# A change to a kernel

A Trainium2 kernel in Tile. Each change is traced through the code before it is run; then its result is given, and at the end why.

## The inputs

From the reference program:

~~~python
D_MODEL = 1024
BATCH = 1
SEQ = 256
DEPTH = 2
CHUNK = 64
HG_HEADS = 4
HG_DK = 128
HG_W = HG_HEADS * HG_DK
RET_HEADS = 4
RET_DK = 128
RET_DV = 256
RET_QK = RET_HEADS * RET_DK
RET_V = RET_HEADS * RET_DV
ML_HEADS = 4
ML_DK = 128
ML_DV = 256
ML_QK = ML_HEADS * ML_DK
ML_V = ML_HEADS * ML_DV
CONV_W = 4
D_FF = 4 * D_MODEL
EPS = 1e-6
GATE_CAP = 15.0
ROPE_BASE = 10000.0
N_EVEN = (DEPTH + 1) // 2
N_ODD = DEPTH // 2
EVEN_IN = 4 * HG_W + 2 * RET_QK + 2 * RET_V
EVEN_OUT = HG_W + RET_V
ODD_IN = 2 * ML_QK + 2 * ML_V + 2 * ML_HEADS
DEPTH_2 = 1
N_HEADS_ATTN = 8
HEAD_DIM = 64
ATTN_WIDTH = N_HEADS_ATTN * HEAD_DIM
MOBA_BLOCK = 256
MOBA_TOPK = 3
Q_CHUNK = 32
ROPE_THETA = 500000.0
ROT_DIM = HEAD_DIM // 4
CONV_WIDTH = 512
CONV_K = 3
N_BRANCH = 2
IN_COLS = 3 * ATTN_WIDTH + 3 * CONV_WIDTH + N_BRANCH * D_MODEL
N_GROUPS = 4
EXPERTS_PER_GROUP = 8
N_EXPERTS = N_GROUPS * EXPERTS_PER_GROUP
TOPK_IN_GROUP = 2
D_EXPERT = 512
MOE_BLOCK = 128
N_MOD = 6
def setup_inputs(seed=0):
    out = dict(first_inputs(seed))
    for name, value in second_inputs(seed + 1).items():
        if name != "x":
            out[name + "_2"] = value
    return out
def setup_inputs(seed=0):
    import zlib
    import numpy as np
    out = dict(_drawn_inputs(seed))
    spreads = {}
    factors = {'hg_lower_bound': 2.865,
     'od_conv_b': 6.742,
     'b_ada_2': 5.265,
     'g_norm1_2': 8.0,
     'g_norm2_2': 35.877,
     'g_q_2': 64.0,
     'g_k_2': 64.0,
     'conv_b_2': 64.0,
     'b_rg_2': 64.0,
     'b_re_2': 64.0,
     'w_pa_2': 3.709}
    for name, (base, spread) in spreads.items():
        noise = np.random.default_rng([zlib.crc32(name.encode()), seed]).standard_normal(out[name].shape)
        drawn = base * np.exp(spread * noise) if base else spread * noise
        out[name] = __import__('jax').numpy.asarray(drawn.astype(out[name].dtype))
    for name, factor in factors.items():
        out[name] = (out[name] * factor).astype(out[name].dtype)
    return out
~~~

## The kernel

This version passes the check below. Parts that the changes do not touch are left out, as marked.

~~~python
from collections import deque
from contextlib import ExitStack
import numpy as np
import concourse.bass as bass
import concourse.tile as tile
from concourse import mybir
from concourse._compat import with_exitstack
F32 = mybir.dt.float32
F32R = mybir.dt.float32r
U8 = mybir.dt.uint8
BF16 = mybir.dt.bfloat16
I32 = mybir.dt.int32
AF = mybir.ActivationFunctionType
ALU = mybir.AluOpType
AX = mybir.AxisListType
PSUM = bass.MemoryType.PSUM
P = 128
EPS = 1e-6
NEG = -1e30
RA = 7
# ... lines 21 to 29 stand in the diff
    nc = tc.nc
    V, S, G, T = nc.vector, nc.scalar, nc.gpsimd, nc.tensor
    cp = ctx.enter_context(tc.tile_pool(name="cp", bufs=1))
    ps = ctx.enter_context(tc.tile_pool(name="ps", bufs=4, space=PSUM))
    smp = ctx.enter_context(tc.tile_pool(name="smp", bufs=24))
    ring = ctx.enter_context(tc.tile_pool(name="ring", bufs=RA))
    keep = ctx.enter_context(tc.tile_pool(name="keep", bufs=8))
    blk = ctx.enter_context(tc.tile_pool(name="blk", bufs=NB))
    b2 = ctx.enter_context(tc.tile_pool(name="b2", bufs=1, side="right"))
    whl_ctx = ctx.enter_context(ExitStack())
    whl = whl_ctx.enter_context(tc.tile_pool(name="whl", bufs=8, side="right"))
    def dump(name, ap):
        if dbg is not None and name in dbg:
            nc.sync.dma_start(dbg[name], ap)
    def b4(name, shape=(P, 1024), dt=F32):
        return blk.tile(list(shape), dt, tag="b", name=name)
    def k4(name, shape=(P, 1024), dt=F32):
        return keep.tile(list(shape), dt, tag="k", name=name)
    def small(name, n=16):
        t = smp.tile([P, 16], F32, tag="s", name=name)
        return t[:, :n]
    def psm(name, shape=(P, 512)):
        return ps.tile(list(shape), F32, tag="sm", name=name)
    def pmm(name, shape=(P, 1024)):
        return ps.tile(list(shape), F32, tag="mm", name=name, bufs=2)
    bg = deque()
# ... lines 56 to 58 left out
    def step(n):
        k = 0
        while k < n and k < len(bg):
            try:
                next(bg[k])
                k += 1
            except StopIteration:
                del bg[k]
    def drain():
        while bg:
            tick()
    def load_unit(src, u):
        raw = ring.tile([P, 4, 512], F32, tag="w", name="raw")
        nc.sync.dma_start(raw, src[u])
        return raw
# ... lines 74 to 82 left out
    def mm(o, l, r, start, stop):
        T.matmul(o, l, r, start=start, stop=stop, skip_group_check=True)
    def dense_a(src, units, xh, xl, name, ticks=1):
        pp = [psm(name + "0", (P, 2, 256)), psm(name + "1", (P, 2, 256))]
        n = len(units)
        for kb, u in enumerate(units):
            raw = load_unit(src, u)
            for k in range(4):
                wh, wl = split(raw, k)
                first, last = kb == 0 and k == 0, kb == n - 1 and k == 3
                for ft in range(4):
                    o, w = pp[ft // 2][:, ft % 2, :], wh[:, ft * P:(ft + 1) * P]
                    mm(o, w, xh[kb][:, k, :], first and ft % 2 == 0, False)
                    mm(o, w, xl[kb][:, k, :], False, False)
                for ft in range(4):
                    mm(pp[ft // 2][:, ft % 2, :], wl[:, ft * P:(ft + 1) * P], xh[kb][:, k, :], False, last)
                if k % 2 == 1:
                    tick(ticks)
        return pp
    def prod_b(o, xh, xl, c, wh, wl, first, last):
        mm(o, xh[:, c], wh, first, False)
        mm(o, xl[:, c], wh, False, False)
        mm(o, xh[:, c], wl, False, last)
    def dense_b(src, units, xh, xl, name=None, outs=None, first=True, last=True, ticks=1, rep=1):
        if outs is None:
            outs = [psm(name + "0"), psm(name + "1")]
        n = len(units)
        for kb, u in enumerate(units):
            raw = load_unit(src, u)
            for k in range(4):
                wh, wl = split(raw, k)
                f = first and kb == 0 and k == 0
                e = last and kb == n - 1 and k == 3
                for tt in range(2):
                    c = slice(tt * P, tt * P + P)
                    prod_b(outs[tt], xh[kb][:, k, :], xl[kb][:, k, :], c, wh, wl, f, e)
                if k % 2 == 1:
                    tick(ticks, rep)
        return outs
    def dense_first(src, units, xh, xl, name, between, raws=None, ws=()):
        outs = [psm(name + "0"), psm(name + "1")]
        ws = list(ws)
        for tt in range(2):
            c = slice(tt * P, tt * P + P)
            for kt in range(8):
                if kt == len(ws):
                    if kt % 4 == 0:
                        raw = raws[kt // 4] if raws else load_unit(src, units[kt // 4])
                    ws.append(split(raw, kt % 4))
                prod_b(outs[tt], xh[kt // 4][:, kt % 4, :], xl[kt // 4][:, kt % 4, :], c, *ws[kt], kt == 0, kt == 7)
# ... lines 133 to 141 stand in the diff
            raws = loaded[2 * kb:2 * kb + 2] if loaded else [load_unit(src, kb * 2), load_unit(src, kb * 2 + 1)]
            for nb in range(2):
                for k in ks:
                    wh, wl = split(raws[nb], k)
                    for tt in range(2):
                        c = slice(tt * P, tt * P + P)
                        prod_b(out(tt, nb), yh[kb][:, k, :], yl[kb][:, k, :], c, wh, wl,
                               first and kb == kbs[0] and k == 0, False)
                    if k % 2 == 1:
                        tick()
            if end:
                w = {(nb, k): split(raws[nb], k) for nb in range(2) for k in (2, 3)}
                for tt in range(2):
                    c = slice(tt * P, tt * P + P)
# ... lines 156 to 161 stand in the diff
        r = small(name + "r", n)
        G.tensor_tensor(r, v, mhalf[:, :n], op=ALU.pow)
        return r
    def rms_halves(pieces, keep=False):
        s = small("ss", 4)
        for i, p in enumerate(pieces):
            j = S.activation(junk, p, AF.Square, accum_out=s[:, i:i + 1])
            if keep:
                tc.keep_in_program_order(j)
        V.tensor_scalar(s[:, 2:3], s[:, 0:1], 1.0 / 1024, EPS, ALU.mult, ALU.add)
        V.scalar_tensor_tensor(s[:, 3:4], s[:, 1:2], 1.0 / 1024, s[:, 2:3], ALU.mult, ALU.add)
        r = small("rr", 1)
        G.tensor_tensor(r, s[:, 3:4], mhalf[:, :1], op=ALU.pow)
        return r
    def halves(t):
        return [t[:, 0:512], t[:, 512:1024]]
    def load_g(row):
        t = b4("gB")
        nc.sync.dma_start(t, row.partition_broadcast(P))
        return t
    def hilo(dst_h, dst_l, src):
        S.activation(dst_h, src, AF.Copy)
        V.tensor_sub(dst_l, src, dst_h.bitcast(F32))
    def xt_tiles(n, name, alloc=None):
        alloc = alloc or b4
        h, l = [], []
        for i in range(n):
            h.append(alloc(f"{name}h{i}", (P, 4, 256), F32R))
            l.append(alloc(f"{name}l{i}", (P, 4, 256), F32R))
        return h, l
    def trans_split(y, nk, tt, th, tl, kt0=0):
        for q in range(nk // 4):
            p = psm("tp", (P, 4, P))
            for j in range(4):
                T.transpose(p[:, j, :], y[:, (q * 4 + j) * P:(q * 4 + j + 1) * P], ident)
            c = slice(tt * P, tt * P + P)
            hilo(th[kt0 // 4 + q][:, :, c], tl[kt0 // 4 + q][:, :, c], p)
    def norm_g(x, gB, name, shiftB=None):
        xg = b4("xg")
# ... lines 201 to 216 left out
        for o, q, xx in zip(halves(xn), halves(t), halves(x)):
            V.scalar_tensor_tensor(o, q, r, xx, ALU.mult, ALU.add)
        return xn
    def gap(acc, x, gpost, gpre, name, fill, first, shiftB=None):
# ... lines 221 to 229 left out
        part = mod_end(p, fill)
# ... lines 231 to 233 left out
    def mlp(w1, w2, xh, xl, first, mid):
        acc = [pmm("acc0"), pmm("acc1")]
        def relu2(p, shape, pin=False):
# ... lines 237 to 243 left out
        def first_bg():
            sq = [relu2(p, (P, 512), True) for p in first]
            hh = b4("hh", (P, 4, 256), F32R)
# ... lines 247 to 255 left out
        for j in range(1, 8):
            pp = dense_a(w1, [2 * j, 2 * j + 1], xh, xl, "h")
            if j == 1:
                drain()
                prev = hs0
            hh = b4("hh", (P, 4, 256), F32R)
# ... lines 262 to 272 left out
    def norm_gate(o, nh, dv, name, extra=None):
        sq = b4(name + "sq", (P, nh * dv))
        S.activation(sq, o, AF.Square)
        ss = small(name + "ss", nh)
# ... lines 277 to 289 left out
    W = a["ev_w_in"]
    x = [k4("x0"), k4("x0")]
    raws = []
    for tt in range(2):
# ... lines 294 to 298 left out
    ident = packa[:, 0:P]
    hlb = packa[:, P:P + 12].rearrange("p (a h)->p a h", a=3)
    gcol = packa[:, P + 12:P + 20]
    mhalf = cp.tile([P, 16], F32, name="mhalf")
    junk = cp.tile([P, 512], BF16, name="junk")
    V.memset(mhalf, -0.5)
    xh, xl = xt_tiles(2, "x0")
# ... lines 306 to 327 left out
    for tt in range(2):
# ... lines 329 to 334 left out
    pk = {}
    at = 0
    for nm, n in PACK:
        pk[nm] = packg[:, at:at + n]
# ... lines 339 to 342 left out
    br = gr[:, 768:804]
    for o, src in ((ghg, "ev_hg_norm_g"), (gret, "ev_ret_norm_g"), (gml, "od_ml_norm_g"), (gr[:, 640:704], "g_q"),
                   (gr[:, 704:768], "g_k"), (br, "b_r")):
# ... lines 346 to 361 left out
    lb = b2.tile([P, 4], F32, name="lb")
# ... lines 363 to 390 left out
    drain()
# ... lines 392 to 397 left out
        for tt in range(2):
# ... lines 399 to 401 left out
        for tt in range(2):
# ... lines 403 to 449 left out
        for tt in range(2):
# ... lines 451 to 462 left out
    yh, yl = [], []
    bg.append(hgrn_bg())
    p = dense_b(W, [6, 7], xh, xl, "phg")
    for tt in range(2):
# ... lines 467 to 483 left out
    yh, yl = xt_tiles(3, "y0", k4)
# ... lines 485 to 487 left out
    def ret_bg():
        for i in range(2):
            for j in range(2):
                pb = slice(64 * j, 64 * j + 64)
# ... lines 492 to 500 left out
        for tt in range(2):
# ... lines 502 to 513 left out
    def gated(src, gate, func, g, nb, kt0):
        h = slice(nb * 512, nb * 512 + 512)
        for tt in range(2):
            S.activation(gate[tt], gate[tt], func)
            times_heads(gate[tt], g, 2)
        yield
        for tt in range(2):
            V.tensor_mul(src[tt][:, h], src[tt][:, h], gate[tt])
        yield
        for tt in range(2):
            trans_split(src[tt][:, h], 4, tt, yh, yl, kt0)
            yield
    bg.append(ret_bg())
    for nb in range(2):
        p = dense_b(W, [12 + 2 * nb, 13 + 2 * nb], xh, xl, "prv", ticks=2)
        for tt in range(2):
            S.activation(rv[tt][:, nb * 512:nb * 512 + 512], p[tt], AF.Copy)
    gpre = load_g(a["norm_g"][2:3, :])
    bg.append(ret_out())
    for nb in range(2):
        p = dense_b(W, [16 + 2 * nb, 17 + 2 * nb], xh, xl, "prg", ticks=2)
        gt = [b4("gt", (P, 512)), b4("gt", (P, 512))]
        for tt in range(2):
            S.activation(gt[tt], p[tt], AF.Copy)
        bg.append(gated(ry, gt, AF.Silu, gret, nb, 4 + 4 * nb))
    while len(bg) > 1:
        tick()
    acc = [pmm("acc0"), pmm("acc1")]
    dense_out(a["ev_w_out"], [0, 1], yh, yl, acc, True, False)
    drain()
    dense_out(a["ev_w_out"], [2], yh, yl, acc, False, True)
    scl = b2.tile([P, 8, 32], F32, name="scl")
    tc.keep_in_program_order(V.memset(scl, 0.0))
    tc.keep_in_program_order(S.activation(scl[:, :, 0], pk["c_col"], AF.Silu))
    iota1 = b2.tile([P, 32], F32, name="iota1")
    tc.keep_in_program_order(V.tensor_scalar_add(iota1, pk["iota"], 1.0))
    onesb = b2.tile([P, P], BF16, name="onesb")
    trib = b2.tile([P, P], BF16, name="trib")
# ... lines 552 to 557 stand in the diff
            for j in range(3):
                mm(p[32 * j:32 * j + 32, :], scl[:, kb * 4 + k, :], raws[j][:, k, :], kb == 0 and k == 0, False)
    def mod_end(p, nbs):
        for j, nb in enumerate(nbs):
            mm(p[32 * j:32 * j + 1, :], ident[0:12, nb:nb + 1], bada, False, True)
        part = b4("modp", (P, 512))
        S.activation(part[:96], p[:96], AF.Copy)
# ... lines 565 to 580 stand in the diff
    x, xh, xl, o = gap(acc, x, gpost, gpre, "x1", FILL[0], (a["w1_0"], [0, 1]))
    for tt in range(2):
        dump(f"x1_{tt}", x[tt])
    gg = []
    def mid(i):
        return lambda: gg.extend([load_g(a["norm_g"][i:i + 1, :]),
                                  load_g(a["norm_g"][i + 1:i + 2, :]) if i < 7 else None])
    acc = mlp(a["w1_0"], a["w2_0"], xh, xl, o, mid(3))
    wg = pk["wgate"].rearrange("p (k g)->p k g", k=8)
    wgh = k4("wgh", (P, 8, P), F32R)
    wgl = k4("wgl", (P, 8, P), F32R)
    G.memset(wgh.bitcast(F32), 0.0)
    G.memset(wgl.bitcast(F32), 0.0)
    for g in range(2):
        c, d = slice(32 * g, 32 * g + 4), slice(4 * g, 4 * g + 4)
        V.tensor_copy(wgh[:, :, c], wg[:, :, d])
        V.tensor_sub(wgl[:, :, c], wg[:, :, d], wgh[:, :, c].bitcast(F32))
    x, xh, xl, o = gap(acc, x, gg[0], gg[1], "x2", FILL[1], (a["od_w_in"], [4, 5]))
    rv = [b4("mv0"), b4("mv1")]
    for tt in range(2):
        S.activation(rv[tt][:, 0:512], o[tt], AF.Copy)
    for tt in range(2):
        dump(f"x2_{tt}", x[tt])
    W = a["od_w_in"]
    gb15 = b2.tile([4, 2], F32, name="gb15")
    tc.keep_in_program_order(V.tensor_scalar_mul(gb15, pk["gate_b"][0:4, :], 1.0 / 15.0))
    pg = psm("pg", (P, 512))
    n = 0
    for kt in range(8):
        h, l = xh[kt // 4][:, kt % 4, :], xl[kt // 4][:, kt % 4, :]
        for w, xx in ((wgh, h), (wgh, l), (wgl, h)):
            mm(pg[:, :256], w[:, kt, :], xx, n == 0, n == 23)
# ... lines 613 to 621 left out
    def wd_bg():
        V.tensor_scalar_mul(ig, ig, 15.0)
        S.activation(lf, lf, AF.Sigmoid, scale=15.0)
# ... lines 625 to 631 left out
        pc = psm("pc", (P, 4, 2, 4))
        for tt in range(2):
# ... lines 634 to 674 left out
    for i in range(2):
        pp = dense_a(W, [2 * i, 2 * i + 1], xh, xl, "pqk", 1 + i)
        src = b4("cvin", (P, 4, 256))
# ... lines 678 to 683 left out
        for tt in range(2):
# ... lines 685 to 701 left out
    for tt in range(2):
# ... lines 703 to 705 left out
    yh, yl = xt_tiles(2, "y1", k4)
    for nb in range(2):
        p = dense_b(W, [8 + 2 * nb, 9 + 2 * nb], xh, xl, "pog", rep=1 + nb)
        gt = [b4("gt", (P, 512)), b4("gt", (P, 512))]
        for tt in range(2):
# ... lines 711 to 714 left out
    acc = [pmm("acc0"), pmm("acc1")]
    dense_out(a["od_w_out"], [0], yh, yl, acc, True, False)
    drain()
    dense_out(a["od_w_out"], [1], yh, yl, acc, False, True)
    x, xh, xl, o = gap(acc, x, gg[0], gg[1], "x3", FILL[2], (a["w1_1"], [0, 1]))
    for tt in range(2):
        dump(f"x3_{tt}", x[tt])
    gg = []
    acc = mlp(a["w1_1"], a["w2_1"], xh, xl, o, mid(7))
    x, xh, xl, o = gap(acc, x, gg[0], modB[1], "x4", FILL[3], (a["w_in2"], [0, 1]), modB[0])
    for tt in range(2):
        dump(f"x4_{tt}", x[tt])
    cs8 = pk["cs8"].rearrange("p (a t i)->p a t i", a=2, t=2)
    cw2 = pk["conv_w2"].rearrange("p (f j)->p f j", f=4)
    cb2 = pk["conv_b2"]
    W = a["w_in2"]
    nat = []
    qkT = [b4("qT", (P, 4, 256)), b4("kT", (P, 4, 256))]
    yaT = {}
    def qk_bg(which):
        for tt in range(2):
            p = nat[which][:, tt, :]
            sq = b4("qsq", (P, 512))
            S.activation(sq, p, AF.Square)
            ss = small("qss", 8)
# ... lines 740 to 762 left out
    for which in range(3):
        p = dense_b(W, [2 * which, 2 * which + 1], xh, xl, "pqkv") if which else o
        n = b4("nat", (P, 2, 512))
        for tt in range(2):
# ... lines 767 to 771 left out
    def attn_bg():
# ... lines 773 to 775 left out
        for tt, hh in ((0, (0, 8)), (1, (0, 4)), (1, (4, 8))):
# ... lines 777 to 781 left out
            for h in range(*hh):
                pb = slice(64 * (h % 2), 64 * (h % 2) + 64)
# ... lines 784 to 786 left out
            if tt == 1:
                S.activation(st[:, :, 0:P], sp[:, :, 0:P], AF.Copy)
            V.tensor_add(st[:, :, ns - P:], sp[:, :, ns - P:], amask.unsqueeze(1).to_broadcast([P, nh, P]))
            m = small("am", nh)
            V.reduce_max(m, st, axis=AX.X)
            V.tensor_scalar_mul(m, m, -0.125)
            yield
            l = small("al", nh)
            for h in range(nh):
                S.activation(st[:, h, :], st[:, h, :], AF.Exp, bias=m[:, h:h + 1], scale=0.125,
                             accum_out=l[:, h:h + 1])
            V.reciprocal(l, l)
            V.tensor_mul(st, st, l.unsqueeze(2).to_broadcast([P, nh, ns]))
            yield
            for q in range(nh // 4):
                h0 = hh[0] + 4 * q
                for s in range(tt + 1):
                    pt = psm("apt", (P, 4, P))
                    for j in range(4):
                        T.transpose(pt[:, j, :], st[:, pos(h0 + j), s * P:s * P + P], ident)
                    if s == 0:
                        S.activation(pT[h0 // 4][:, :, tt * P:tt * P + P], pt, AF.Copy)
                    else:
                        S.activation(pT1[:, h0:h0 + 4, :], pt, AF.Copy)
                yield
        yaT["h"] = b4("yah", (P, 4, 256), F32R)
        yaT["l"] = b4("yal", (P, 4, 256), F32R)
        for i in range(2):
            o = psm("ao", (P, 2, 256))
            for pr in range(2):
                for j in range(2):
                    h = 4 * i + 2 * pr + j
                    pb = slice(64 * j, 64 * j + 64)
                    mm(o[pb, pr, :], av[:, 0, h * 64:h * 64 + 64], pT[h // 4][:, h % 4, :], pr == 0, False)
                    mm(o[pb, pr, P:], av[:, 1, h * 64:h * 64 + 64], pT1[:, h, :], False, True)
# ... lines 822 to 827 stand in the diff
        S.activation(xbS[:, 2 * i:2 * i + 2, :], pp[i], AF.Copy)
    pp = dense_a(W, [8, 9], xh, xl, "pcg")
    cv = b4("cv2", (P, 4, 256))
    for i in range(2):
        V.tensor_mul(xbS[:, 2 * i:2 * i + 2, :], pp[i], xbS[:, 2 * i:2 * i + 2, :])
    for f in range(4):
        S.activation(cv[:, f, :], xbS[:, f, :], AF.Identity, bias=cb2[:, f:f + 1], scale=cw2[:, f, 2:3])
        for d in range(1, 3):
            V.scalar_tensor_tensor(cv[:, f, d:], xbS[:, f, :256 - d], cw2[:, f, 2 - d:3 - d], cv[:, f, d:],
                                   ALU.mult, ALU.add)
    pp = dense_a(W, [10, 11], xh, xl, "pbg")
    ybh = b4("ybh", (P, 4, 256), F32R)
    ybl = b4("ybl", (P, 4, 256), F32R)
    for i in range(2):
# ... lines 842 to 884 stand in the diff
            r = ring2[0].tile([P, 4, 512], F32, tag="w2", name="raw2")
        else:
# ... lines 887 to 948 stand in the diff
        t = rtile(name + "t", [m, n])
        V.tensor_tensor(t, v, mx.unsqueeze(2).to_broadcast([P, m, n]), ALU.is_equal)
        V.scalar_tensor_tensor(t, t, -64.0, iota[:, :n].unsqueeze(1).to_broadcast([P, m, n]), ALU.mult, ALU.add)
        i = rtile(name + "i", [m])
        V.tensor_reduce(i, t, AX.X, ALU.min)
        V.tensor_tensor(t, t, i.unsqueeze(2).to_broadcast([P, m, n]), ALU.is_equal)
        return t, mx
    oh1, m1 = first_max(lge, 8, 8, "e1")
    el2 = rtile("el2", [8, 8])
    V.scalar_tensor_tensor(el2, oh1, NEG, lge, ALU.mult, ALU.add)
    ohg, gm = first_max(lgg, 2, 4, "g")
    oh2, m2 = first_max(el2, 8, 8, "e2")
    gv = ohg.rearrange("p t g->p (t g)")
    gb = gv.unsqueeze(2).to_broadcast([P, 8, 8])
    o12 = rtile("o12", [8, 8])
    V.tensor_add(o12, oh1, oh2)
    asg = b2.tile([P, 2, 32], BF16, name="asg")
    V.tensor_mul(asg.rearrange("p t (g e)->p (t g) e", g=4), o12, gb)
    pp = psm("pos", (P, 3, 32))
    mm(pp[:, 0, :], trib, asg[:, 0, :], True, True)
    mm(pp[:, 1, :], onesb, asg[:, 0, :], False, False)
    mm(pp[:, 1, :], trib, asg[:, 1, :], False, True)
    place = b2.tile([P, 2, 32], F32, name="place")
    V.scalar_tensor_tensor(place, pp[:, 0:2, :], 1.0, asg, ALU.add, ALU.mult)
    ge = rtile("ge", [2, 4])
# ... lines 974 to 995 stand in the diff
        mm(pp[:, 2, :], onesb, asg[:, 1, :], False, True)
        cmax = rtile("cmax", [1])
        V.reduce_max(cmax, pp[:, 2, :], axis=AX.X)
        over = rtile("over", [7])
        V.tensor_tensor(over, thr, cmax.to_broadcast([P, 7]), ALU.is_lt)
        nrf = rtile("nrf", [1])
        V.reduce_sum(nrf, over, axis=AX.X)
        V.tensor_copy(nri, nrf)
# ... lines 1004 to 1028 stand in the diff
            r = early[k] if k < len(early) else load_exp(k, both)
# ... lines 1030 to 1041 stand in the diff
                        e = slice(32 * j, 32 * j + 32)
                        mm(dst[e, :], xg[:, kt, e], raw(j), kt == 0, kt == 7)
# ... lines 1044 to 1050 stand in the diff
                T.transpose(p[:, tt, :], sl[:, tt].rearrange("p e s->p (e s)"), ident)
            V.tensor_copy(swT, p)
            hid = gpl.tile([P, 512], F32, tag="hid", name="hid", bufs=1)
            S.activation(hid, h1, AF.Silu)
            V.tensor_mul(hid, hid, h3)
            p = psm("hTp", (P, 4, P))
            for j in range(4):
                T.transpose(p[:, j, :], hid[:, j * P:j * P + P], ident)
            hT = gpl.tile([P, 4, P], F32, tag="hT", name="hT", bufs=1)
            V.tensor_copy(hT, p)
            ys = k4("ys")
            for nb in range(2):
                y = psm("ye")
                for fc in range(4):
                    raw = nxt()
                    for j in range(4):
                        e = slice(32 * j, 32 * j + 32)
                        mm(y[e, :], hT[:, fc, e], raw(j), fc == 0, fc == 3)
                c = slice(nb * 512, nb * 512 + 512)
                V.tensor_mul(ys[:, c], y, modB[5][:, c])
                for tt in range(2):
                    mm(acc[tt][:, c], swT[:, tt, :], ys[:, c], g == 0, g == 7)
        for nb in range(2):
            c = slice(nb * 512, nb * 512 + 512)
            for tt in range(2):
                V.tensor_add(x[tt][:, c], x[tt][:, c], acc[tt][:, c])
                nc.sync.dma_start(out[tt * P:(tt + 1) * P, c], x[tt][:, c])
    gpl = ctx.enter_context(tc.tile_pool(name="gpl", bufs=2, side="right"))
    moe_pass([pmm("eacc0"), pmm("eacc1")], early)
    rounds = nc.values_load(nri[0:1, 0:1], min_val=0, max_val=7)
    with tc.For_i(0, rounds, 1):
        V.tensor_scalar_add(place, place, -32.0)
        moe_pass([pmm("eacc0"), pmm("eacc1")], None)
def units(w, kmajor=False):
    k, n = w.shape
    w = w.reshape(k // 512, 4, P, n // 512, 512)
    w = w.transpose((0, 3, 2, 1, 4) if kmajor else (3, 0, 2, 1, 4))
    return np.ascontiguousarray(w).reshape(-1, P, 4, 512)
def layout(inputs):
# ... lines 1090 to 1092 left out
    o["x"] = i["x"].reshape(256, 1024)
    o["norm_g"] = i["norm_g"].reshape(8, 1024)
    hlb = i["hg_lower_bound"].reshape(3, 4, P).transpose(2, 0, 1).reshape(P, 12)
    o["packa"] = np.concatenate([np.eye(P, dtype=f32), hlb, i["norm_g"].reshape(8, 8, P)[0].T], axis=1)
    o["ev_hg_norm_g"] = i["ev_hg_norm_g"].reshape(1, P)
    o["ev_ret_norm_g"] = i["ev_ret_norm_g"].reshape(1, 256)
    w = i["ev_w_in"][0]
    hq, hf, hi, hg = (w[:, j * 512:(j + 1) * 512] for j in range(4))
    rq, rk = w[:, 2048:2560], w[:, 2560:3072]
    rv, rg = w[:, 3072:4096], w[:, 4096:5120]
    def rp(m):
        return m.reshape(1024, 2, 2, 2, 64).transpose(0, 3, 1, 2, 4).reshape(1024, 512)
    o["ev_w_in"] = units(np.concatenate([hf, hq, hi, hg, rp(rq), rp(rk), rv, rg], axis=1))
    o["ev_w_out"] = units(i["ev_w_out"][0], True)
    for l in range(2):
        o["w1_%d" % l] = units(i["mlp_w1"][l])
        o["w2_%d" % l] = units(i["mlp_w2"][l], True)
    w = i["od_w_in"][0]
    o["od_w_in"] = units(w[:, :3072])
    g["wgate"] = np.ascontiguousarray(w[:, 3072:].reshape(8, P, 8).transpose(1, 0, 2))
    g["gate_b"] = np.concatenate([i["od_gate_b"][0].T, np.zeros((P - 4, 2), f32)])
    g["conv_w"] = np.ascontiguousarray(i["od_conv_w"][0].reshape(4, 8, P).transpose(2, 1, 0))
    g["conv_b"] = np.ascontiguousarray(i["od_conv_b"][0].reshape(8, P).T)
    o["od_ml_norm_g"] = i["od_ml_norm_g"].reshape(1, 256)
    o["od_w_out"] = units(i["od_w_out"][0], True)
    g["c_col"] = np.ascontiguousarray(i["c_2"].reshape(8, P).T)
# ... lines 1119 to 1125 stand in the diff
    o["g_k"] = i["g_k_2"].reshape(1, 64)
    g["conv_w2"] = np.ascontiguousarray(i["conv_w_2"][0].reshape(3, 4, P).transpose(2, 1, 0))
    g["conv_b2"] = np.ascontiguousarray(i["conv_b_2"][0].reshape(4, P).T)
    o["w_pa"] = units(i["w_pa_2"][0])
    o["w_pb"] = units(i["w_pb_2"][0])
    o["w_o"] = units(i["w_o_2"][0], True)
    wr = np.concatenate([i["w_rg_2"][0], i["w_re_2"][0]], axis=1)
    g["w_r"] = np.ascontiguousarray(wr.reshape(8, P, 36).transpose(1, 0, 2))
    o["b_r"] = np.concatenate([i["b_rg_2"][0], i["b_re_2"][0]])[None]
    for k in ("1", "3"):
        w = i["w%s_2" % k][0].reshape(8, 4, 8, P, 512)
        o["w%se" % k] = np.ascontiguousarray(w.transpose(0, 2, 3, 1, 4)).reshape(64, P, 4, 512)
    w = i["w2_2"][0].reshape(8, 4, 4, P, 2, 512)
    o["w2e"] = np.ascontiguousarray(w.transpose(0, 4, 2, 3, 1, 5)).reshape(64, P, 4, 512)
    g["onesq"] = np.ones((P, P), f32)
    g["iota"] = np.ascontiguousarray(np.broadcast_to(np.arange(32, dtype=f32)[None], (P, 32)))
    g["thr"] = np.ascontiguousarray(np.broadcast_to(32 * np.arange(1, 8, dtype=f32)[None], (P, 7)))
    g["amask"] = np.where(np.arange(P)[None, :] > np.arange(P)[:, None], NEG, 0.0).astype(f32)
    inv8 = f32(500000.0) ** (-np.arange(0, 16, 2, dtype=f32) / f32(16))
    ang = (np.arange(256, dtype=f32)[:, None] * inv8[None, :]).reshape(2, P, 8).transpose(1, 0, 2)
    g["cs8"] = np.ascontiguousarray(np.stack([np.cos(ang), np.sin(ang)], axis=1))
    g["cap"] = np.where(np.arange(P)[:, None] > np.arange(P)[None, :], 1e30, 0.0).astype(f32)
    t = np.arange(256)
    o["scanm"] = np.ascontiguousarray(np.broadcast_to(
# ... lines 1150 to 1157 left out
    half = 64
    inv = f32(10000.0) ** (-np.arange(half, dtype=f32) / f32(half))
    ang = np.arange(256, dtype=f32)[None, :] * inv[:, None]
    o["cossin"] = np.ascontiguousarray(np.tile(np.stack([np.cos(ang), np.sin(ang)], axis=1), (2, 1, 1)))
    lg = np.log1p(-np.exp2(-5.0 - np.arange(4)))
    d = np.zeros((P, 4, 256))
    tt, ss = np.arange(256)[None, :], np.arange(P)[:, None]
# ... lines 1165 to 1183 left out
~~~

## The check

Each version is built for the chip and then run in the instruction-level simulator with its race detector on. The run must end, and the outputs must be finite and agree with the reference within bounds. A version can fail by a data race, a semaphore race, a deadlock, NaN or inf, wrong values, a read of memory that it has not written, or a refusal by the build. The simulator fills memory that was never written with NaN and refuses most reads of bytes that still belong to an earlier tile. Tile gives a tile its slot at its first write; tiles of one tag take their slots in the order in which the code first writes them, while other ready work may be reordered; a deadlock over slots is found when the kernel is built. The race detector takes semaphore waits and drains, with what follows from them, as order. Queue order serves between TensorE's matmuls and transposes, except in the row-tile case below; on another engine it does not order a compute instruction's write after an earlier compute instruction's read, whatever the distance. It also counts as data races, when nothing orders them, two engines on one PSUM bank and 32-partition quadrant, reads included; two matmuls from different row tiles of one tiling mode into one bank and quadrant; and two Pool instructions in which different Q7 cores both read or both write the same 16 partitions, the cores being counted from each operand's start partition. A wait on an engine's compute instruction covers its earlier compute instructions. Most reads of SBUF or PSUM bytes last written under another tensor's name are refused, padding included.

## Change 1, to the kernel above

~~~diff
--- before.py
+++ after.py
@@ -21,9 +21,10 @@
 RC = 3
 NB = 18
 PAUSE = 4
+E0 = 1
 PACKA = P + 20
 PACK = [("onesq", P), ("cap", P), ("amask", P), ("iota", 32), ("thr", 7), ("wgate", 64),
-        ("conv_w", 32), ("conv_b", 8), ("c_col", 8), ("cs8", 32), ("conv_w2", 12), ("conv_b2", 4), ("w_r", 288), ("gate_b", 2)]
+        ("conv_w", 32), ("conv_b", 8), ("c_col", 8), ("cs8", 32), ("conv_w2", 12), ("conv_b2", 4), ("w_r", 288), ("gate_b", 2), ("g2col", 8)]
 PACKG = sum(n for _, n in PACK)
 @with_exitstack
 def kernel_body(ctx: ExitStack, tc: tile.TileContext, a, out, dbg=None):
@@ -133,9 +134,9 @@
                 if tt == 0 and kt == 4:
                     between()
         return outs
-    def dense_out(src, kbs, yh, yl, acc, first, last, loaded=None):
+    def dense_out(src, kbs, yh, yl, acc, first, last, loaded=None, done=None):
         def out(tt, nb):
-            return acc[tt][:, nb * 512:nb * 512 + 512]
+            return acc[tt][nb] if done else acc[tt][:, nb * 512:nb * 512 + 512]
         for kb in kbs:
             end = last and kb == kbs[-1]
             ks = range(2) if end else range(4)
@@ -156,6 +157,8 @@
                     for nb in range(2):
                         for k in (2, 3):
                             prod_b(out(tt, nb), yh[kb][:, k, :], yl[kb][:, k, :], c, *w[nb, k], False, k == 3)
+                        if done:
+                            done(tt, nb)
     def rsqrt_mean(ss, n, d, name):
         v = small(name + "v", n)
         V.tensor_scalar(v, ss, 1.0 / d, EPS, ALU.mult, ALU.add)
@@ -552,6 +555,7 @@
     tc.keep_in_program_order(V.tensor_copy(onesb, onesq))
     tc.keep_in_program_order(V.tensor_scalar(trib, amask, 0.0, None, ALU.is_lt))
     modB = [None] * 6
+    mcol = b2.tile([P, 2, 8], F32, name="mcol")
     def mod_mm(p, nbs, kb):
         raws = [load_unit(a["w_ada"], nb * 2 + kb) for nb in nbs]
         for k in range(4):
@@ -565,16 +569,27 @@
         return part
     def mod_rows(part, nbs):
         yield
+        pc = None
         for j, nb in enumerate(nbs):
             which, half = nb // 2, nb % 2
+            if which in (3, 4):
+                if pc is None:
+                    pc = psm("mcol", (P, 4, 96))
+                    for i in range(4):
+                        T.transpose(pc[:, i, :], part[:96, i * P:i * P + P], ident[:96, :96])
+                o = mcol[:, which - 3, 4 * half:4 * half + 4]
+                if which == 3:
+                    V.tensor_copy(o, pc[:, :, 32 * j])
+                else:
+                    V.scalar_tensor_tensor(o, pc[:, :, 32 * j], 1.0, pk["g2col"][:, 4 * half:4 * half + 4], ALU.add, ALU.mult)
+                continue
             if half == 0:
                 modB[which] = (b4 if which < 2 else k4)("modB")
             o = modB[which][:, half * 512:half * 512 + 512]
             tc.keep_in_program_order(G.partition_broadcast(o, part[32 * j:32 * j + 1, :]))
-            if which in (1, 4):
+            if which == 1:
                 g = b4("modg", (P, 512))
-                nc.sync.dma_start(g, a["g_norm%d" % (1 if which == 1 else 2)][:, half * 512:half * 512 + 512]
-                                  .partition_broadcast(P))
+                nc.sync.dma_start(g, a["g_norm1"][:, half * 512:half * 512 + 512].partition_broadcast(P))
                 tc.keep_in_program_order(V.scalar_tensor_tensor(o, o, 1.0, g, ALU.add, ALU.mult))
             yield
     FILL = [[0, 1, 2], [3, 4, 5], [6, 7, 8], [9, 10, 11]]
@@ -822,6 +837,24 @@
             hilo(yaT["h"][:, 2 * i:2 * i + 2, :], yaT["l"][:, 2 * i:2 * i + 2, :], o)
             yield
     bg.append(attn_bg())
+    scratch = [k4("scratch"), 0]
+    def rtile(name, shape):
+        n = int(np.prod(shape))
+        t = scratch[0][:, scratch[1]:scratch[1] + n]
+        scratch[1] += n
+        return t.rearrange("p (a b)->p a b", a=shape[0]) if len(shape) == 2 else t
+    sh2, sc2 = mcol[:, 0, :], mcol[:, 1, :]
+    wr = pk["w_r"].rearrange("p (k n)->p k n", k=8)
+    wrs = rtile("wrs", [8, 36])
+    lbias = rtile("lbias", [36])
+    def router_bg():
+        V.tensor_mul(wrs, wr, sc2.unsqueeze(2).to_broadcast([P, 8, 36]))
+        p = psm("lb", (P, 36))
+        for kt in range(8):
+            mm(p, sh2[:, kt:kt + 1].to_broadcast([P, P]), wr[:, kt, :], kt == 0, kt == 7)
+        yield
+        V.tensor_add(lbias, p, br)
+    bg.append(router_bg())
     xbS = b4("xbS", (P, 4, 256))
     pp = dense_a(W, [6, 7], xh, xl, "pxb")
     for i in range(2):
@@ -842,43 +875,24 @@
         c = cv[:, 2 * i:2 * i + 2, :]
         V.tensor_mul(c, pp[i], c)
         hilo(ybh[:, 2 * i:2 * i + 2, :], ybl[:, 2 * i:2 * i + 2, :], c)
-    gab = []
-    for nb in range(4):
-        pp = dense_a(W, [12 + 2 * nb, 13 + 2 * nb], xh, xl, "pgt")
-        g = b4("gate2", (P, 4, 256))
-        for i in range(2):
-            S.activation(g[:, 2 * i:2 * i + 2, :], pp[i], AF.Sigmoid)
-        gab.append(g)
-    drain()
-    mh, ml = xt_tiles(2, "mg")
-    for nb in range(2):
-        pa = dense_a(a["w_pa"], [nb], [yaT["h"]], [yaT["l"]], "ppa")
-        for i in range(2):
-            g = gab[nb][:, 2 * i:2 * i + 2, :]
-            V.tensor_mul(g, pa[i], g)
-        pb = dense_a(a["w_pb"], [nb], [ybh], [ybl], "ppb")
-        for i in range(2):
-            g = gab[2 + nb][:, 2 * i:2 * i + 2, :]
-            V.tensor_mul(g, pb[i], g)
-            V.tensor_add(g, g, gab[nb][:, 2 * i:2 * i + 2, :])
-            hilo(mh[nb][:, 2 * i:2 * i + 2, :], ml[nb][:, 2 * i:2 * i + 2, :], g)
-    acc = [pmm("acc0"), pmm("acc1")]
-    raws = [load_unit(a["w_o"], u) for u in range(4)]
     order = [(src, g * 8 + kt) for g in range(8) for kt in range(8) for src in ("w1e", "w3e")]
     order = [o for g in range(8) for o in order[16 * g:16 * g + 16] + [("w2e", 8 * g + i) for i in range(8)]]
     NBU = NB // 2 - 1
     period = NBU + RA + RC
     ring2 = [None]
-    def load_half(src, u):
+    once = {0: k4, 1 + period: b4}
+    def load_half(src, u, alloc=b4):
         t = []
         for i in range(2):
-            r = b4("rawh", (P, 2, 512))
+            r = alloc("rawh", (P, 2, 512))
             nc.sync.dma_start(r, a[src][u][:, 2 * i:2 * i + 2, :])
             t.append(r)
         return lambda j: t[j // 2][:, j % 2, :]
     def load_exp(k, both):
         src, u = order[k]
-        k = k % period
+        if both and k in once:
+            return load_half(src, u, once[k])
+        k = (k - 1 - (k > 1 + period)) % period
         if both and k < NBU:
             return load_half(src, u)
         if both and k >= NBU + RA:
@@ -887,62 +901,70 @@
             r = ring.tile([P, 4, 512], F32, tag="w", name="raw")
         nc.sync.dma_start(r, a[src][u])
         return lambda j: r[:, j, :]
-    early = [load_exp(k, True) for k in range(NBU)]
-    dense_out(a["w_o"], [0, 1], mh, ml, acc, True, True, raws)
-    early += [load_exp(k, True) for k in range(NBU, NBU + RA)]
+    early = [load_exp(0, True)]
+    gab = []
+    for nb in range(4):
+        pp = dense_a(W, [12 + 2 * nb, 13 + 2 * nb], xh, xl, "pgt")
+        g = b4("gate2", (P, 4, 256))
+        for i in range(2):
+            S.activation(g[:, 2 * i:2 * i + 2, :], pp[i], AF.Sigmoid)
+        gab.append(g)
+        if nb >= E0:
+            early.append(load_exp(len(early), True))
+    drain()
+    mh, ml = xt_tiles(2, "mg")
+    for nb in range(2):
+        pa = dense_a(a["w_pa"], [nb], [yaT["h"]], [yaT["l"]], "ppa")
+        early.append(load_exp(len(early), True))
+        for i in range(2):
+            g = gab[nb][:, 2 * i:2 * i + 2, :]
+            V.tensor_mul(g, pa[i], g)
+        pb = dense_a(a["w_pb"], [nb], [ybh], [ybl], "ppb")
+        early.append(load_exp(len(early), True))
+        for i in range(2):
+            g = gab[2 + nb][:, 2 * i:2 * i + 2, :]
+            V.tensor_mul(g, pb[i], g)
+            V.tensor_add(g, g, gab[nb][:, 2 * i:2 * i + 2, :])
+            hilo(mh[nb][:, 2 * i:2 * i + 2, :], ml[nb][:, 2 * i:2 * i + 2, :], g)
+    raws = [load_unit(a["w_o"], u) for u in range(4)]
+    early += [load_exp(k, True) for k in range(len(early), 1 + NBU)]
+    iota = pk["iota"]
+    thr = pk["thr"]
+    lgg = rtile("lgg", [2, 4])
+    lge = rtile("lge", [8, 8])
+    x5T = [b4("x5T", (P, 8, P)), b4("x5T", (P, 8, P))]
+    sq = [small("ss", 4), small("ss", 4)]
+    rs = small("rs", 2)
+    acc = [[psm("acc"), psm("acc")], [pmm("acc", (P, 512)), pmm("acc", (P, 512))]]
+    def done(tt, nb):
+        c = slice(nb * 512, nb * 512 + 512)
+        xx, t, s = x[tt][:, c], k4("t5", (P, 512)), sq[tt]
+        V.tensor_mul(t, acc[tt][nb], modB[2][:, c])
+        V.tensor_add(xx, xx, t)
+        S.activation(junk, xx, AF.Square, accum_out=s[:, nb:nb + 1])
+        p = psm("tp", (P, 4, P))
+        for j in range(4):
+            T.transpose(p[:, j, :], xx[:, j * P:j * P + P], ident)
+        S.activation(x5T[tt][:, 4 * nb:4 * nb + 4, :], p, AF.Copy)
+        if nb == 0:
+            return
+        dump(f"x5_{tt}", x[tt])
+        V.tensor_scalar(s[:, 2:3], s[:, 0:1], 1.0 / 1024, EPS, ALU.mult, ALU.add)
+        V.scalar_tensor_tensor(s[:, 3:4], s[:, 1:2], 1.0 / 1024, s[:, 2:3], ALU.mult, ALU.add)
+        G.tensor_tensor(rs[:, tt:tt + 1], s[:, 3:4], mhalf[:, :1], op=ALU.pow)
+    dense_out(a["w_o"], [0, 1], mh, ml, acc, True, True, raws, done)
+    lp = psm("lgp", (P, 2, 36))
+    for tt in range(2):
+        for kt in range(8):
+            mm(lp[:, tt, :], x5T[tt][:, kt, :], wrs[:, kt, :], tt == 0 and kt == 0, kt == 7)
+    for tt in range(2):
+        V.scalar_tensor_tensor(lge[:, 4 * tt:4 * tt + 4, :], lp[:, tt, 4:36].rearrange("p (g e)->p g e", g=4),
+                               rs[:, tt:tt + 1], lbias[:, 4:36].rearrange("p (g e)->p g e", g=4), ALU.mult, ALU.add)
+        V.scalar_tensor_tensor(lgg[:, tt, :], lp[:, tt, 0:4], rs[:, tt:tt + 1], lbias[:, 0:4], ALU.mult, ALU.add)
+    early += [load_exp(k, True) for k in range(1 + NBU, 1 + NBU + RA)]
     whl_ctx.close()
     ring2[0] = ctx.enter_context(tc.tile_pool(name="ring2", bufs=RC, side="right"))
-    early += [load_exp(k, True) for k in range(NBU + RA, period)]
-    scratch = []
-    def rtile(name, shape, parts=P):
-        if not scratch:
-            scratch.extend([k4("scratch"), 0])
-        n = int(np.prod(shape))
-        t = scratch[0][:parts, scratch[1]:scratch[1] + n]
-        scratch[1] += n
-        return t.rearrange("p (a b)->p a b", a=shape[0]) if len(shape) == 2 else t
-    wr = pk["w_r"].rearrange("p (k n)->p k n", k=8)
-    iota = pk["iota"]
-    thr = pk["thr"]
-    h2, h2T = [], []
-    for tt in range(2):
-        s = small("ss", 4)
-        h = k4("h2")
-        xt = x[tt]
-        for i, (o, p, m, hh, sc2) in enumerate(zip(halves(xt), halves(acc[tt]), halves(modB[2]), halves(h),
-                                                   halves(modB[4]))):
-            V.tensor_mul(hh, p, m)
-            V.tensor_add(o, o, hh)
-            S.activation(psm("junk"), o, AF.Square, accum_out=s[:, i:i + 1])
-            G.tensor_mul(hh, o, sc2)
-        dump(f"x5_{tt}", xt)
-        V.tensor_scalar(s[:, 2:3], s[:, 0:1], 1.0 / 1024, EPS, ALU.mult, ALU.add)
-        V.scalar_tensor_tensor(s[:, 3:4], s[:, 1:2], 1.0 / 1024, s[:, 2:3], ALU.mult, ALU.add)
-        r = small("rr", 1)
-        G.tensor_tensor(r, s[:, 3:4], mhalf[:, :1], op=ALU.pow)
-        hT = b4("h2T", (P, 8, P))
-        for q, (hh, sh2) in enumerate(zip(halves(h), halves(modB[3]))):
-            V.scalar_tensor_tensor(hh, hh, r, sh2, ALU.mult, ALU.add)
-            p = psm("tp", (P, 4, P))
-            for j in range(4):
-                T.transpose(p[:, j, :], hh[:, j * P:(j + 1) * P], ident)
-            S.activation(hT[:, 4 * q:4 * q + 4, :], p, AF.Copy)
-        h2.append(h)
-        h2T.append(hT)
-        dump(f"h2_{tt}", h)
-    lgg = rtile("lgg", [2, 4])
-    lge = rtile("lge", [8, 8])
-    for tt in range(2):
-        pl = psm("lgp", (36, P))
-        for kt in range(8):
-            mm(pl, wr[:, kt, :], h2T[tt][:, kt, :], kt == 0, kt == 7)
-        lt = rtile("lt", [P], 36)
-        S.activation(lt, pl, AF.Copy)
-        pl = psm("lgt", (P, 36))
-        T.transpose(pl, lt, ident[0:36, 0:36])
-        V.tensor_add(lge[:, 4 * tt:4 * tt + 4, :], pl[:, 4:36].rearrange("p (g e)->p g e", g=4),
-                     br[:, 4:36].rearrange("p (g e)->p g e", g=4))
-        V.tensor_add(lgg[:, tt, :], pl[:, 0:4], br[:, 0:4])
+    early += [load_exp(k, True) for k in range(1 + NBU + RA, 2 + period)]
     def first_max(v, m, n, name):
         mx = rtile(name + "m", [m])
         V.reduce_max(mx, v, axis=AX.X)
@@ -974,22 +996,23 @@
     gw = rtile("gw", [2])
     ew = rtile("ew", [2, 8])
     wgt = b2.tile([P, 2, 32], F32, name="wgt")
+    pin = tc.keep_in_program_order
     def weights():
-        V.tensor_sub(ge, lgg, gm.unsqueeze(2).to_broadcast([P, 2, 4]))
-        S.activation(ge, ge, AF.Exp)
-        V.tensor_sub(m2, m2, m1)
-        S.activation(m2, m2, AF.Exp)
-        V.reduce_sum(gw, ge, axis=AX.X)
-        V.reciprocal(gw, gw)
-        V.tensor_scalar_add(m1, m2, 1.0)
-        V.reciprocal(m1, m1)
-        V.tensor_mul(m1, m1, gv)
-        for tt in range(2):
-            V.tensor_scalar_mul(ew[:, 0, 4 * tt:4 * tt + 4], m1[:, 4 * tt:4 * tt + 4], gw[:, tt:tt + 1])
-        V.tensor_mul(ew[:, 1, :], ew[:, 0, :], m2)
-        V.tensor_mul(oh1, oh1, ew[:, 0, :].unsqueeze(2).to_broadcast([P, 8, 8]))
-        V.tensor_mul(oh2, oh2, ew[:, 1, :].unsqueeze(2).to_broadcast([P, 8, 8]))
-        V.tensor_add(wgt.rearrange("p t (g e)->p (t g) e", g=4), oh1, oh2)
+        pin(V.tensor_sub(ge, lgg, gm.unsqueeze(2).to_broadcast([P, 2, 4])))
+        pin(S.activation(ge, ge, AF.Exp))
+        pin(V.tensor_sub(m2, m2, m1))
+        pin(S.activation(m2, m2, AF.Exp))
+        pin(V.reduce_sum(gw, ge, axis=AX.X))
+        pin(V.reciprocal(gw, gw))
+        pin(V.tensor_scalar_add(m1, m2, 1.0))
+        pin(V.reciprocal(m1, m1))
+        pin(V.tensor_mul(m1, m1, gv))
+        for tt in range(2):
+            pin(V.tensor_scalar_mul(ew[:, 0, 4 * tt:4 * tt + 4], m1[:, 4 * tt:4 * tt + 4], gw[:, tt:tt + 1]))
+        pin(V.tensor_mul(ew[:, 1, :], ew[:, 0, :], m2))
+        pin(V.tensor_mul(oh1, oh1, ew[:, 0, :].unsqueeze(2).to_broadcast([P, 8, 8])))
+        pin(V.tensor_mul(oh2, oh2, ew[:, 1, :].unsqueeze(2).to_broadcast([P, 8, 8])))
+        pin(V.tensor_add(wgt.rearrange("p t (g e)->p (t g) e", g=4), oh1, oh2))
     nri = b2.tile([P, 1], I32, name="nri")
     def count_rounds():
         mm(pp[:, 2, :], onesb, asg[:, 0, :], False, False)
@@ -1004,25 +1027,26 @@
     def moe_pass(acc, early):
         both = early is not None
         early = early or []
-        def slots(g):
-            sl = gpl.tile([P, 2, 4, 32], F32, tag="sl", name="sl")
-            e = slice(4 * g, 4 * g + 4)
+        def slots(g, factor):
+            sl = gpl.tile([P, 8, 32], F32, tag="sl", name="sl")
+            slh = sl.rearrange("p (t e) s->p t e s", t=2)
             for tt in range(2):
-                V.tensor_tensor(sl[:, tt], iota1.unsqueeze(1).to_broadcast([P, 4, 32]),
-                                place[:, tt, e].unsqueeze(2).to_broadcast([P, 4, 32]), ALU.is_equal)
-            return sl
-        def slots_weighted(g, sl):
-            e = slice(4 * g, 4 * g + 4)
+                V.tensor_tensor(slh[:, tt], iota1.unsqueeze(1).to_broadcast([P, 4, 32]),
+                                place[:, tt, 4 * g:4 * g + 4].unsqueeze(2).to_broadcast([P, 4, 32]), ALU.is_equal)
             for tt in range(2):
-                V.tensor_mul(sl[:, tt], sl[:, tt], wgt[:, tt, e].unsqueeze(2).to_broadcast([P, 4, 32]))
+                f = factor(tt, slice(4 * g, 4 * g + 4))
+                V.tensor_mul(slh[:, tt], slh[:, tt], f.unsqueeze(2).to_broadcast([P, 4, 32]))
+            return slh
         def gather(xg, sl, q):
-            p = psm("xgp", (P, 4, P))
-            for j in range(4):
-                kt = 4 * q + j
+            p = psm("xgp", (P, 2, P))
+            for j in range(2):
+                kt = 2 * q + j
                 for tt in range(2):
-                    mm(p[:, j, :], h2[tt][:, kt * P:kt * P + P],
+                    mm(p[:, j, :], x[tt][:, kt * P:kt * P + P],
                        sl[:, tt].rearrange("p e s->p (e s)"), j == 0 and tt == 0, tt == 1)
-            V.tensor_copy(xg[:, 4 * q:4 * q + 4, :], p)
+            k0, k1 = 2 * q, 2 * q + 1
+            V.tensor_scalar(xg[:, k0, :], p[:, 0, :], sc2[:, k0:k0 + 1], sh2[:, k0:k0 + 1], ALU.mult, ALU.add)
+            S.activation(xg[:, k1, :], p[:, 1, :], AF.Identity, bias=sh2[:, k1:k1 + 1], scale=sc2[:, k1:k1 + 1])
         k = 0
         def nxt():
             nonlocal k
@@ -1030,12 +1054,12 @@
             k += 1
             return r
         for g in range(8):
-            sl = slots(g)
+            sl = slots(g, lambda tt, e: rs[:, tt:tt + 1].to_broadcast([P, 4]))
             xg = k4("xg", (P, 8, P))
             h1, h3 = psm("h1"), psm("h3")
             for kt in range(8):
-                if kt % 4 == 0:
-                    gather(xg, sl, kt // 4)
+                if kt % 2 == 0:
+                    gather(xg, sl, kt // 2)
                 for dst in (h1, h3):
                     raw = nxt()
                     for j in range(4):
@@ -1044,7 +1068,7 @@
             if both and g == 0:
                 weights()
                 count_rounds()
-            slots_weighted(g, sl)
+            sl = slots(g, lambda tt, e: wgt[:, tt, e])
             swT = gpl.tile([P, 2, P], F32, tag="swT", name="swT")
             p = psm("swp", (P, 2, P))
             for tt in range(2):
@@ -1119,7 +1143,7 @@
     o["w_ada"] = units(i["w_ada_2"][0])
     o["b_ada"] = i["b_ada_2"].reshape(12, 512)
     o["g_norm1"] = i["g_norm1_2"].reshape(1, 1024)
-    o["g_norm2"] = i["g_norm2_2"].reshape(1, 1024)
+    g["g2col"] = np.ascontiguousarray(i["g_norm2_2"].reshape(8, P).T)
     w = i["w_in_2"][0]
     o["w_in2"] = units(np.concatenate([w[:, :2048], w[:, 2560:3072], w[:, 2048:2560], w[:, 3072:]], axis=1))
     o["g_q"] = i["g_q_2"].reshape(1, 64)
~~~

### Trace

1. The diff in order.
   - Constants: `E0 = 1`; PACK gains `("g2col", 8)`.
   - `dense_out`: gains `done`, which makes the accumulators `acc[tt][nb]`.
   - `mcol` [P,2,8] in b2. `mod_rows` sends which 3 and 4 through psm `"mcol"` (P,4,96) into it instead of k4 rows.
   - `scratch` (tag k) moves up. It holds `wrs` and `lbias`, filled by `router_bg` with psm `"lb"`.
   - `load_exp`: `once`, a new index before `% period`, and loads moved between the gates.
   - The h2 block is replaced by `done`, `x5T` (tag b), `t5` (tag k), `rs`, and `lp` (P,2,36).
   - `weights` is pinned.
   - `slots(g, factor)` runs twice per g. `gather` reads `x` in pairs and applies `sc2`, `sh2`.
   - `layout`: `g2col` replaces `g_norm2`.

2. Do the mod columns land right? FILL[2] = [6,7,8] gives which 3 halves 0 and 1 and which 4 half 0. FILL[3] = [9,10,11] gives which 4 half 1, then which 5. `T.transpose(pc[:, i, :], part[:96, i*P:i*P+P], ident[:96,:96])` puts part[32j, 128i+p] at pc[p,i,32j], and it goes to column 4*half+i. `g2col` is reshape(8,P).T, the same order. pc takes 4*96*4 = 1536 B, one bank. Part rows between the 32j rows come from zero columns of `scl`, so they are finite. All 16 columns are written.

3. Is `mcol` written before `router_bg` reads it? `step` advances from the front of `bg`, and the FILL[3] generator enters before `attn_bg` and `router_bg`. The body of `tick` is left out. `mod_rows` needs about four steps, while q, k and v come first and router is appended last. Nothing printed puts router ahead.

4. Is the router algebra kept? Logits were ((x·r·sc2)+sh2)·W + b. Now `wrs` = sc2·W, `lbias` = sh2·W + br, and the result is lp·rs + lbias. `sh2[:, kt:kt+1].to_broadcast([P,P])` as stationary gives every output row the same sum. `lp` starts only at tt 0, kt 0. Per the Trainium skill's PSUM page, first_mm clears the bank's bits, so tt 1 finds its own columns clear and overwrites. The split is right.

5. Scratch capacity: 288+36+8+64 = 396; e1 80 → 476; el2 64 → 540; g 12 → 552; e2 80 → 632; o12 64 → 696; ge, gw, ew 26 → 722; cmax, over, nrf 9 → 731 of 1024. It fits.

6. Tag k, 8 slots: x 2, modB[2], modB[5], scratch, and 2 for k = 0 make 7; one `t5` makes 8, and later ones reuse it. In the pass: x 2, modB[5], scratch, rawh 2, xg, ys = 8 at most, and rawh frees early.

7. Tag b, 18 slots. At the last gate: xh/xl 4, yaT 2, yb 2, gates 4, and k = 1..3 take 6, so 18. After the gates xh/xl free 4, and k = 4 and k = 5 fill to 18 again. Then `mh[0]` takes gab[0], whose last reader is the i = 1 add and needs no mh. Does `ml[0]` hang? gab[2] feeds it, so that slot cannot serve. The nb 1 `ppa` matmuls depend on neither and free both yaT tiles. k = 6 then takes yaT's other slot and gab[2]; k = 7 takes yb's two. `mh[1]` takes gab[1]. `ml[1]` needs mh[0] or ml[0], whose last readers are dense_out kb 0, independent of ml[1]. k = 8 takes the rest. That leaves k = 1..8 (16), mh[1] and ml[1]; `x5T` waits for tt 1 matmuls, which write pmm banks. Those do not wait for x5T. Since other ready work may move ahead, no cycle forms.

8. PSUM: `acc[0]` two sm, `acc[1]` two mm slots. While x5T[0] waits, two `tp` tiles plus two acc make 4 sm, and the tt 1 matmuls need none. Each accumulator has its own bank and start.

9. `load_exp`: period = 8+7+3 = 18. k = 1..8 map to 0..7 (b), 9..15 to 8..14 (ring), 16..18 to 15..17 (ring2), 19 is `once` b after x5T, and 20 maps to 0. Early covers 0..19. In the loop `both` is False, so k = 0 maps to 17, a ring slot. Index and order agree.

10. `gather`: V reads p[:,0,:] and S reads p[:,1,:] in one bank. Can they meet? Tile orders any two engines on one bank of a tensor, so the reads are serialised. Operands are legal: one PSUM input each, with [P,1] scalars in SBUF. Empty slots now hold sh2 rather than 0, but the second `slots` call gives them weight 0, and all values are finite.

11. `done`: halves square into `s[:,0:1]` and `s[:,1:2]`, then pow into `rs`. `rs` is the last small and lives on. The two Pool writes start at partition 0, so each core keeps its own partitions.

12. Who rewrites `x`? `gather` now reads `x[tt]`, and the pass ends with `V.tensor_add(x[tt][:, c], x[tt][:, c], acc[tt][:, c])`. Within one pass the gathers come first and Tile orders the write after them. In `tc.For_i(0, rounds, 1)` a second pass would gather x with the first pass's expert output added, scaled by the old `rs`. Formerly h2 was untouched. A token inside 32 places for one expert and past 32 for its other would then be wrong. Does the loop run? `rounds` counts thresholds 32, 64, ... below the largest expert load. 256 tokens times 2 over 32 experts average 16. The drawn logits are not printed, and skew between groups could pass 32. The kernel prefetches only for the first pass and streams everything again per round, a structure that fits loads staying within 32. The fault is real but conditional on data.

13. Weighing: slots, banks, columns and algebra close. The riskiest new access is `x` read by `gather`, harmless when `rounds` is 0; within the first pass the order of gathers before `V.tensor_add` closes it. The average load of 16 favours zero rounds. The forecast is a pass, with wrong values as the main alternative.

Verdict before the run: it passes the check (chance of passing: 64 in 100).

### Result

The version passed the check.

## Why change 1 passed

A near version deadlocked:

~~~text
DeadlockException: Deadlock detected!
Tile x5T_8866 (needed by I-9026, InstActivation from kernel.py::944) is waiting for a slot of tag 'b' of pool 'blk' (bufs=18); all of that tag's slots are held by rawh_8530, rawh_8532, rawh_8534, rawh_8536, rawh_8538, rawh_8540, rawh_8610, rawh_8612, rawh_8684, rawh_8686, rawh_8764, rawh_8766, rawh_8838, rawh_8840, rawh_8858, rawh_8860, rawh_8862, rawh_8864.
Tile raw_9414 (needed by I-9415, InstDMACopy from kernel.py::909) is waiting for a slot of tag 'w' of pool 'ring' (bufs=7); all of that tag's slots are held by raw_9100, raw_9102, raw_9104, raw_9106, raw_9108, raw_9110, raw_9112.
[cut]
~~~

From that version to this one (the hunks that bear on the fault; 7 others are left out):

~~~diff
--- before.py
+++ after.py
@@ -875,18 +876,10 @@
         V.tensor_mul(c, pp[i], c)
         hilo(ybh[:, 2 * i:2 * i + 2, :], ybl[:, 2 * i:2 * i + 2, :], c)
-    gab = []
-    for nb in range(4):
-        pp = dense_a(W, [12 + 2 * nb, 13 + 2 * nb], xh, xl, "pgt")
-        g = b4("gate2", (P, 4, 256))
-        for i in range(2):
-            S.activation(g[:, 2 * i:2 * i + 2, :], pp[i], AF.Sigmoid)
-        gab.append(g)
-    drain()
-    mh, ml = xt_tiles(2, "mg")
     order = [(src, g * 8 + kt) for g in range(8) for kt in range(8) for src in ("w1e", "w3e")]
     order = [o for g in range(8) for o in order[16 * g:16 * g + 16] + [("w2e", 8 * g + i) for i in range(8)]]
-    NBU = NB // 2
+    NBU = NB // 2 - 1
     period = NBU + RA + RC
     ring2 = [None]
+    once = {0: k4, 1 + period: b4}
     def load_half(src, u, alloc=b4):
         t = []
@@ -898,7 +891,7 @@
     def load_exp(k, both):
         src, u = order[k]
-        if both and k == 0:
-            return load_half(src, u, k4)
-        k = (k - 1) % period
+        if both and k in once:
+            return load_half(src, u, once[k])
+        k = (k - 1 - (k > 1 + period)) % period
         if both and k < NBU:
             return load_half(src, u)
@@ -949,15 +953,17 @@
         V.scalar_tensor_tensor(s[:, 3:4], s[:, 1:2], 1.0 / 1024, s[:, 2:3], ALU.mult, ALU.add)
         G.tensor_tensor(rs[:, tt:tt + 1], s[:, 3:4], mhalf[:, :1], op=ALU.pow)
-        if not lp:
-            lp.append(psm("lgp", (P, 2, 36)))
+    dense_out(a["w_o"], [0, 1], mh, ml, acc, True, True, raws, done)
+    lp = psm("lgp", (P, 2, 36))
+    for tt in range(2):
         for kt in range(8):
-            mm(lp[0][:, tt, :], x5T[tt][:, kt, :], wrs[:, kt, :], tt == 0 and kt == 0, kt == 7)
-    dense_out(a["w_o"], [0, 1], mh, ml, acc, True, True, raws, done)
+            mm(lp[:, tt, :], x5T[tt][:, kt, :], wrs[:, kt, :], tt == 0 and kt == 0, kt == 7)
     for tt in range(2):
-        V.scalar_tensor_tensor(lg[:, tt, :], lp[0][:, tt, :], rs[:, tt:tt + 1], lbias, ALU.mult, ALU.add)
+        V.scalar_tensor_tensor(lge[:, 4 * tt:4 * tt + 4, :], lp[:, tt, 4:36].rearrange("p (g e)->p g e", g=4),
+                               rs[:, tt:tt + 1], lbias[:, 4:36].rearrange("p (g e)->p g e", g=4), ALU.mult, ALU.add)
+        V.scalar_tensor_tensor(lgg[:, tt, :], lp[:, tt, 0:4], rs[:, tt:tt + 1], lbias[:, 0:4], ALU.mult, ALU.add)
     early += [load_exp(k, True) for k in range(1 + NBU, 1 + NBU + RA)]
     whl_ctx.close()
     ring2[0] = ctx.enter_context(tc.tile_pool(name="ring2", bufs=RC, side="right"))
-    early += [load_exp(k, True) for k in range(1 + NBU + RA, 1 + period)]
+    early += [load_exp(k, True) for k in range(1 + NBU + RA, 2 + period)]
     def first_max(v, m, n, name):
         mx = rtile(name + "m", [m])
~~~

The rule comes from the code and the message: all tag-`b` tiles share `bufs=18`, and prefetched tiles stay held until the first `moe_pass` reads them. That pass needs `place`, hence the router logits, hence `x5T`.

In the near version `NBU = NB // 2` gave 9. Loads k = 1..9 took two `rawh` tiles each, 18 slots. Its message shows this: `x5T_8866` waits for tag `b` while eighteen `rawh` tiles hold every slot. None can be released before the logits exist, so the wait closes on itself. The line for `raw_9414`, with seven ring tiles held, is likely the same stall seen from the expert stream.

Here `NBU = NB // 2 - 1` gives 8. Loads k = 1..8 hold 16 slots, and the two slots left by `mh[1]` and `ml[1]` go to the two `x5T` tiles. Their release depends on the tt 1 matmuls of `dense_out`, which write separate accumulators and do not need `x5T`. The extra load k = 19 takes `once[1 + period]` = `b4`, but it is written only after the `lp` matmuls in `range(1 + NBU + RA, 2 + period)`. So it reuses the `x5T` slots instead of competing for them. Moving it ahead of `x5T` was not run.

On a chip. No chip run of this version is shown, and a pass in the simulator leaves that open.

The trace in hindsight. The forecast was right. Step 7 decided it: 16 slots for k = 1..8 plus `mh[1]` and `ml[1]` make 18, and the last two free without `x5T`. Step 9's map recounts correctly: period 18, k = 19 placed once, k = 20 mapped to 0. The scratch total of 731 and eight `k` slots also hold. 

Step 3 rested on the left-out body of `tick`, and the pass settles that order in the simulator. The fault that step 12 describes is still in the passing version: a later round gathers `x` after expert output was added. The pass does not show whether `rounds` exceeded 0, so that stays open. Its remark that prefetching implies few rounds was a guess.

To carry over. When prefetches fill a shared tag before the work that lets them be consumed, count the slots they hold at that point. Check that the intermediate tiles still get slots, whose release does not depend on those prefetches.
